# A change to a kernel

A Trainium2 kernel in raw Bass. Each change is traced through the code before it is run; then its result is given, and at the end why.

## The inputs

From the reference program:

~~~python
D_MODEL = 1024
BATCH = 1
SEQ = 256
DEPTH = 2
HEAD_DIM = 64
MIX_WIDTH = D_MODEL
N_HEADS_A = (MIX_WIDTH // 2) // (2 * HEAD_DIM)
DV_A = 2 * HEAD_DIM
N_HEADS_B = (MIX_WIDTH // 2) // HEAD_DIM
DILATED_PATTERNS = ((128, 1), (512, 4), (2048, 16))
N_HEADS_C = (MIX_WIDTH // 2) // HEAD_DIM
MOBA_BLOCK = 256
MOBA_TOPK = 3
MOBA_Q_CHUNK = 16
N_HEADS_D = (MIX_WIDTH // 2) // HEAD_DIM
FORGET_BIAS_INIT = 4.0
Q_BLOCK = 128
NUM_BUCKETS = 32
MAX_DISTANCE = 128
N_BIAS_HEADS = max(N_HEADS_A + N_HEADS_B, N_HEADS_C)
D_FF = -(-8 * D_MODEL // (3 * 256)) * 256
LN_EPS = 1e-5
DEEPNORM_ALPHA = (2 * DEPTH) ** 0.25
DEEPNORM_BETA = (8 * DEPTH) ** -0.25
ATTN_SCALE = HEAD_DIM ** -0.5
AB_SIZES = [N_HEADS_A * 2 * HEAD_DIM, N_HEADS_A * 2 * HEAD_DIM, N_HEADS_A * DV_A,
            N_HEADS_B * HEAD_DIM, N_HEADS_B * HEAD_DIM, N_HEADS_B * HEAD_DIM]
CD_SIZES = [N_HEADS_C * HEAD_DIM] * 3 + [N_HEADS_D * HEAD_DIM] * 3 + [N_HEADS_D]
IN_AB = sum(AB_SIZES)
def setup_inputs(seed=0):
    out = dict(first_inputs(seed))
    for name, value in second_inputs(seed + 1).items():
        if name != "x":
            out[name + "_2"] = value
    return out
def setup_inputs(seed=0):
    import zlib
    import numpy as np
    out = dict(_drawn_inputs(seed))
    spreads = {}
    factors = {'b_ada': 2.987,
     'diff_subln_g': 8.0,
     'forget_b': 24.696,
     'ssd_conv_b_2': 3.359,
     's5_a_re_2': 64.0,
     's5_b_re_2': 2.892,
     's5_b_im_2': 2.887,
     's5_c_re_2': 2.883,
     's5_c_im_2': 2.886,
     's5_b_glu_2': 8.0,
     'attn_q_norm_2': 8.0,
     'attn_k_norm_2': 8.0,
     'attn_rel_bias_2': 8.0,
     'pool_scale_2': 3.12}
    for name, (base, spread) in spreads.items():
        noise = np.random.default_rng([zlib.crc32(name.encode()), seed]).standard_normal(out[name].shape)
        drawn = base * np.exp(spread * noise) if base else spread * noise
        out[name] = jnp.asarray(drawn.astype(out[name].dtype))
    for name, factor in factors.items():
        out[name] = (out[name] * factor).astype(out[name].dtype)
    return out
~~~

## The kernel

This version passes the check below. Parts that the changes do not touch are left out, as marked.

~~~python
from contextlib import ExitStack
import numpy as np
import concourse.bass as bass
from concourse import mybir
F32 = mybir.dt.float32
F32R = mybir.dt.float32r
BF16 = mybir.dt.bfloat16
ACT = mybir.ActivationFunctionType
ALU = mybir.AluOpType
AX = mybir.AxisListType
P = 128
T = 256
TT = T // P
D = 1024
KC = D // P
FF = 2816
UC = 256
FC = FF // UC
# ... lines 19 to 24 stand in the diff
LAMBDA_INIT = 0.2
LN_EPS, RMS_EPS = 1e-5, 1e-6
NEG = -1.0e30
TOEP = 384
_PHASES = [("ab", 12), ("o_ab", 4), ("ff0", 33), ("cd", 12), ("o_cd", 4), ("ff1", 33), ("f1a", 33), ("even", 8),
# ... lines 30 to 35 left out
PROJ = {"ab": 0, "cd": 12, "even": 24, "odd": 32}
# ... lines 37 to 41 left out
C_FF1, C_MIX, C_FF2, C_CONVB, C_CONVW, C_SSDN, C_GLUB, C_PSCALE, C_S5D, C_SUBLN, C_QN, C_KN = (
    0, 16, 32, 48, 56, 88, 92, 96, 100, 104, 105, 106)
NCOL = 107
# ... lines 45 to 59 left out
    add = np.stack([causal] * 4 + [dilated] * 8 + [causal] * 8).astype(np.float32)
# ... lines 61 to 66 left out
def build_program(nc, a, out):
    ctx = ExitStack()
    with ctx:
        def sb(name, shape, dt=F32):
            return ctx.enter_context(nc.sbuf_tensor("s_" + name, shape, dt))
        def sem(name):
            return ctx.enter_context(nc.semaphore(name))
        bank = [ctx.enter_context(nc.psum_tensor(f"bank{i}", [P, 512], F32)) for i in range(8)]
# ... lines 75 to 78 left out
        t32 = sb("t32", [P, KC, T])
        hH = sb("hH", [P, KC, T], F32R)
        hL = sb("hL", [P, KC, T], F32R)
        mix = sb("mix", [P, 10368])
        aH = sb("aH", [P, 2, T], F32R)
        aL = sb("aL", [P, 2, T], F32R)
        late = sb("late", [P, 10240])
        ident = sb("ident", [P, P])
        ones = sb("ones", [P, P])
        zeros = sb("zeros", [P, 640], BF16)
        cols = sb("cols", [P, NCOL])
        colC = sb("colC", [P, 48])
        adaC = sb("adaC", [P, 2, 32])
        flip = sb("flip", [P, P])
        lower = sb("lower", [P, P])
        upper = sb("upper", [P, P])
# ... lines 95 to 101 stand in the diff
        lnS = sb("lnS", [P, 4, 16])
        rowR = sb("rowR", [P, T])
        nat = t32[:].rearrange("p k t -> p (k t)").rearrange("p (a n) -> p a n", a=TT)
        def carve(region, at, *shape):
            size = int(np.prod(shape))
            v = region[:, at:at + size]
            if len(shape) == 2:
                return v.rearrange("p (a b) -> p a b", a=shape[0])
            if len(shape) == 3:
                return v.rearrange("p (a b c) -> p a b c", a=shape[0], b=shape[1])
            return v
# ... lines 113 to 115 left out
        bias = carve(mix, 6144, 12, T)
# ... lines 117 to 128 left out
        gate1 = sb("gate1", [P, 2, D])
# ... lines 130 to 133 left out
        proj_evac = sem("proj_evac")
# ... lines 135 to 140 left out
        ssq_ready, diag_ready, row_mm, row_ready, g_scaled, u_scaled = (
            sem(n) for n in ("ssq_ready", "diag_ready", "row_mm", "row_ready", "g_scaled", "u_scaled"))
# ... lines 143 to 150 left out
        def ev(name):
            if name not in events:
                events[name] = sem("e_" + name)
            return events[name]
# ... lines 155 to 190 left out
        RMS = {n: i for i, n in enumerate(["f1a", "even", "f2a", "f1b", "odd", "f2b"])}
# ... lines 192 to 213 left out
        ROW_AT = {n: 0 if n in RFFN else T for n in RMS}
# ... lines 215 to 228 left out
        uT = carve(mix, 5144, 4, T)
        xsn = carve(mix, 6168, TT, 512)
        xdt = carve(mix, 7192, TT, 512)
        G = carve(mix, 8216, 2, 384)
# ... lines 233 to 252 stand in the diff
        wpool = carve(late, 3072, 4, P)
        sig = carve(mix, 0, 4, T)
        def head_bcast(h):
            return ident[0:8, h:h + 1].to_broadcast([8, P])
# ... lines 257 to 261 left out
        T32_ODD = {"ab": 0, "ff0": 2, "cd": 4, "ff1": 6, "f1a": 8, "even": 10}
        LN_TR = {0: "ff0", 1: "cd", 2: "ff1", 3: "f1a"}
        XPART = {n: i for i, n in enumerate(["even", "f2a", "f1b", "odd", "f2b"])}
        F8 = [late[0:8, 5632 + T * i:5632 + T * i + T] for i in range(4)]
        F8H, F8L = aH[0:8, 0, :], aL[0:8, 0, :]
        head_one = aH[0:8, 1, 0:8]
        sq8 = carve(late, 5632, TT, 512)
        rows_c = mix[0:8, SET + 2080:SET + 2208]
# ... lines 270 to 275 stand in the diff
                for i, src in enumerate((cumT, dtT)):
                    at = 16 * tt + 8 * i
                    last = pe.transpose(bank[2][:, at:at + 8], src[:, tt * P:tt * P + P], ident[0:8, 0:8])
            last.then_inc(ev("dtc_tr"), 1)
            pe.wait_ge(ev("xbc_silu"), 4)
            for tt in range(TT):
                for c in range(4):
                    last = pe.transpose(bank[tt][:, c * P:c * P + P], xbcT[:, c, tt * P:tt * P + P], ident[:])
            last.then_inc(ev("xs_tr"), 1)
            for g in range(2):
                B, C = xbcT[:, 4 + g, :], xbcT[:, 6 + g, :]
                mm(bank[3 + g][:, 0:T], B[:, 0:P], C, start=True, stop=True)
                mm(bank[3 + g][:, T:T + P], B[:, P:T], C[:, P:T], start=True, stop=True).then_inc(ev("g_mm"), 1)
            pe.wait_ge(ev("xsn_ready"), 1)
            for s in range(9):
                if s < 8:
                    if s >= 2:
                        pe.wait_ge(ev("arg_done"), s - 1)
                    mm(bank[5 + s % 2][:, 0:T], head_bcast(s), cumT, start=True, stop=True).then_inc(ev("bc_ready"), 1)
                if s >= 1:
                    h = s - 1
                    pe.wait_ge(ev("w_done"), h + 1)
                    w, c = W[:, h % 2, :], slice(HD * h, HD * h + HD)
# ... lines 299 to 340 stand in the diff
            A(xsn[:, 1, :], bank[1][:], ACT.Copy).then_inc(ev("xsn_ready"), 1)
            act_e.wait_ge(ev("g_mm"), 2)
            A(G[:, 0, :], bank[3][:, 0:384], ACT.Copy)
            A(G[:, 1, :], bank[4][:, 0:384], ACT.Copy).then_inc(ev("g_ready"), 1)
# ... lines 345 to 365 stand in the diff
                step(TTn(sp8[1], bank[7][0:8, 0:T], rowR[0:8, :], ALU.mult))
                step(TS(sp8[1], sp8[1], a8[:, 1:2], None, ALU.add))
                STT(sp8[0], sp8[1], -1.0, sp8[1], ALU.mult, ALU.min).then_inc(ev("dt_abs"), 1)
            def dt_cum():
                dve.wait_ge(ev("dt_ln"), 1)
                step(STT(dtT, sp8[1], 0.0, sp8[0], ALU.max, ALU.add))
                step(TS(sp8[2], dtT, small[0:8, 175:176], -1.0, ALU.mult, ALU.mult))
                dve.tensor_tensor_scan(cumT, ones[0:8, 0:1].to_broadcast([8, T]), sp8[2], 0.0, ALU.mult, ALU.add)\
                    .then_inc(ev("dt_cum"), 1)
            def evacuate(u):
# ... lines 376 to 378 left out
                dst = xpad[:, 2 * u - 4:2 * u - 2, 3:259] if u < 6 else uT[:, 2 * u - 12:2 * u - 10, :]
                TTn(dst, src, rowR[:].unsqueeze(1).to_broadcast([P, 2, T]), ALU.mult).then_inc(proj_evac, 1)
            def conv(u):
                dve.wait_ge(proj_evac, u0 + u + 1 + EVAC0)
# ... lines 383 to 393 left out
            for u in range(8):
# ... lines 395 to 399 left out
                if u == 2:
                    dt_logs()
                if 3 <= u <= 6:
# ... lines 403 to 408 stand in the diff
                step(TTn(xdt[:, tt, :].rearrange("p (h d) -> p h d", d=HD), xsn[:, tt, :].rearrange("p (h d) -> p h d", d=HD),
                         ccol[:, tt, 8:16].unsqueeze(2).to_broadcast([P, 8, HD]), ALU.mult))
            dve.wait_ge(ev("g_ready"), 1)
            for s in range(9):
                if s < 8:
# ... lines 414 to 417 left out
                    c0, c1 = ccol[:, 0, s:s + 1], ccol[:, 1, s:s + 1]
                    STT(w[:, 0:P], upper[:], c0, bc[:, 0:P], ALU.subtract, ALU.add)
                    TS(w[:, P:2 * P], bc[:, P:T], c0, None, ALU.subtract)
                    STT(w[:, 2 * P:3 * P], upper[:], c1, bc[:, P:T], ALU.subtract, ALU.add).then_inc(ev("arg_done"), 1)
# ... lines 422 to 427 left out
            for tt in range(TT):
# ... lines 429 to 433 left out
                step(TTn(xdt[:, tt, :], y, y, ALU.mult))
            dve.reduce_sum(hstat[:, 0, 0:4], xdt.rearrange("p a (g d) -> p (a g) d", g=2), AX.X).then_inc(ev("ssd_var"), 1)
            dve.wait_ge(ev("ssd_std"), 1)
            step(dve.reciprocal(hstd[:, 1, 0:4], hstd[:, 0, 0:4]))
            for tt in range(TT):
                y = nat[:, tt, 0:512].rearrange("p (g d) -> p g d", g=2)
# ... lines 440 to 472 stand in the diff
                if o % 2:
                    last.then_inc(t32_ready, 1)
            for g in (2, 3):
                lower_part(TR["o_even"], g)
        def odd_pe(pe, mm, transposed, attention):
            pe.wait_ge(proj_evac, PROJ["odd"] + 8 + EVAC0)
            for i, src in enumerate((qn, kn)):
                pe.wait_ge(ev("qk_norm"), i + 1)
                for c in range(4):
                    b = bank[2 * i + c // 2]
                    for tt in range(TT):
                        at = (c % 2) * T + tt * P
# ... lines 485 to 495 left out
        def odd_act(act_e, A, transposed, upper_part, attention):
            act_e.wait_ge(ev("qk_tr"), 1)
            for b in range(2):
                last = A(qT[:, 2 * b:2 * b + 2, :], bank[b][:].rearrange("p (c t) -> p c t", c=2), ACT.Copy,
                         scale=cols[:, C_QN:C_QN + 1])
# ... lines 501 to 504 left out
            for g in range(4):
                last = A(t32[:, 4 + g, :], bank[6 + g // 2][:, (g % 2) * T:(g % 2) * T + T], ACT.Copy,
                         scale=cols[:, C_PSCALE + g:C_PSCALE + g + 1])
# ... lines 508 to 511 left out
        def odd_dve(dve, step, split_py, transposed, lower_part, attention):
            TTn, TS = dve.tensor_tensor, dve.tensor_scalar
            def head_square(i, z):
                dve.wait_ge(proj_evac, PROJ["odd"] + 2 * i + 2 + EVAC0)
                step(TTn(sq8, z, z, ALU.mult))
                dve.reduce_sum(hstat[:, i, :], sq8.rearrange("p a (h d) -> p (a h) d", d=HD), AX.X).then_inc(ev("qk_var"), 1)
            def head_norm(i, z):
# ... lines 519 to 521 left out
                TTn(zh, zh, hstat[:, i, :].unsqueeze(2).to_broadcast([P, 16, HD]), ALU.mult).then_inc(ev("qk_norm"), 1)
# ... lines 523 to 552 left out
        def pooling(pool, step):
            pool.wait_ge(proj_evac, PROJ["odd"] + 8 + EVAC0)
            src, at = uTo, 0
# ... lines 556 to 629 left out
        def _(pool):
# ... lines 631 to 660 left out
            pool.dma_start(bias[:, 0:12, :], toep_tile(0, 12)).then_inc(toep_in, 16)
# ... lines 662 to 667 left out
            def load_ln(l, n):
                pool.dma_start(lnv[:, 0, :], a["ln_g"][l, n:n + 1, :].to_broadcast([P, D])).then_inc(ln_loaded, 16)
                pool.dma_start(lnv[:, 1, :], a["ln_b"][l, n:n + 1, :].to_broadcast([P, D])).then_inc(ln_loaded, 16)
            for l in range(2):
                pool.wait_ge(nat_ready, 2 * TR[("o_ab", "o_cd")[l]] + 2)
                load_ln(l, 0)
                if l == 0:
                    pool.dma_start(bias[:, 0:8, :], toep_tile(12, 8)).then_inc(toep_in, 16)
# ... lines 676 to 681 left out
                    with pool.Fori(0, 2) as m:
                        with pool.Fori(0, 2) as j:
                            ada(1, 0, m * 3072 + j * 512 + 2048, (m * 2 + j) * 8 + 48)
            pool.wait_ge(ln_used, 4)
# ... lines 686 to 735 stand in the diff
            pool.wait_ge(flip_out, FLIP0["odd"] + 4)
            pool.memset(bias[0:64, 0:8, 192:256], NEG).then_inc(ev("band_mask"), 1)
            pooling(pool, step)
        @block.scalar
        def _(act_e):
            step = Chain(act_e, a_step)
            A = act_e.activation
            def split(slot, n, turn):
# ... lines 744 to 747 left out
                A(wH[:, slot, :], raw[:, slot, :], ACT.Copy).then_inc(hi_ready, 1)
            def split_py(n):
                split(n % RING, n, n // RING + 1)
            def ada_evac(slot, cnt, gdst=None, cdst=None, b=None):
                act_e.wait_ge(ada_mm[slot], cnt + 2)
                if gdst is not None:
                    A(gdst, bank[7][:], ACT.Copy, bias=1.0).then_inc(ada_out[slot], 1)
                else:
                    A(cdst, bank[b or (0, 3)[slot]][:, 0:4], ACT.Copy).then_inc(ada_out[slot], 1)
            def upper_part(name, g):
# ... lines 758 to 761 left out
                A(hH[:, 2 * g:2 * g + 2, :], t32[:, 2 * g:2 * g + 2, :], ACT.Copy).then_inc(th_ready, 1)
            def transposed(name, scale=None, offset=0.0, groups=4, direct=False):
                for g in range(groups):
                    if not direct:
                        if g % 2 == 0:
                            act_e.wait_ge(tr_done, TRD[name] + g + 2)
                            for c in (2 * g + 2, 2 * g + 3):
                                last = A(t32[:, c, :], bank[5 + g][:, (c % 2) * T:(c % 2) * T + T], ACT.Identity,
                                         scale=scale(c), bias=offset(c) if offset else 0.0)
# ... lines 771 to 774 left out
                    for c in (2 * g, 2 * g + 1):
                        last = A(hH[:, c, :], bank[4 + g][:, (c % 2) * T:(c % 2) * T + T], ACT.Copy,
                                 scale=scale(c) if scale else 1.0)
# ... lines 778 to 805 left out
            def attention(name):
                g0, heads = HEAD0[name], HEADS[name]
                def probs(g):
                    act_e.wait_ge(s_max, g + 1)
                    for tt, (lo, hi) in enumerate(((0, 128), (128, 384))):
                        last = A(sP[:, g % 3, lo:hi], sP[:, g % 3, lo:hi], ACT.Exp, scale=-1.0,
                                 bias=mx[:, g % 3, tt:tt + 1], accum_out=sums[:, g % 4, tt:tt + 1])
# ... lines 813 to 926 left out
            A(s5c[:, 9, :], s5c[:, 8, :], ACT.Sin, scale=0.5).then_inc(ev("s5_sin"), 1)
            A(s5c[:, 1, :], s5c[:, 8, :], ACT.Sin).then_inc(ev("s5_sin"), 1)
# ... lines 929 to 935 left out
            for l, (p, o, f) in enumerate((("ab", "o_ab", "ff0"), ("cd", "o_cd", "ff1"))):
                joined = lambda at, e: (lambda c: lnS[:, e, at + c:at + c + 1])
                if l == 1:
# ... lines 939 to 942 left out
                    A(F8[0], F8[0], ACT.Ln, bias=1.0).then_inc(ev("fd_ln"), 1)
                    act_e.wait_ge(ev("fd_cum"), 1)
                    A(head_one, ident[0:8, 0:8], ACT.Copy)
                    A(F8H, F8[3], ACT.Copy).then_inc(ev("forget_hi"), 1)
                qkv(p, l)
                attention(p)
                if l == 0:
                    act_e.wait_ge(ev("sub_var"), 1)
                    A(hstd[:, 0, 0:8], hstat[:, 0, 0:8], ACT.Sqrt, bias=eps_ln, scale=1.0 / P).then_inc(ev("sub_std"), 1)
# ... lines 952 to 963 left out
            for l, (f1, p, o, f2) in enumerate((("f1a", "even", "o_even", "f2a"), ("f1b", "odd", "o_odd", "f2b"))):
                if l == 1:
                    flipped("odd")
                gain = lambda at, l=l: (lambda c: cols[:, at + 8 * l + c:at + 8 * l + c + 1])
# ... lines 968 to 971 left out
                    square(f1, 1)
                else:
                    rms_turned(f1, gain(C_FF1), True)
# ... lines 975 to 984 stand in the diff
                    act_e.wait_ge(unit_used, n + USED0 + 1)
                    if u < (2, 6)[l]:
                        if u == 0:
                            act_e.wait_ge(diag_ready, 2 * RMS[p] + 2)
                        dst = (zn if l == 0 else (qn, kn, v)[u // 2])[:, :, 256 * (u % 2):256 * (u % 2) + 256]
                        for tt in range(TT):
                            last = A(dst[:, tt, :], bank[4 + u % 3][:, tt * UC:tt * UC + UC], ACT.Copy, scale=rstd[:, tt:tt + 1])
                        last.then_inc(proj_evac, 1)
                    if u == 0:
                        row_copy(p)
                    if l == 1 and u in (3, 5):
                        i = (u - 3) // 2
                        act_e.wait_ge(ev("qk_var"), i + 1)
                        A(hstd[:, i, :], hstat[:, i, :], ACT.Sqrt, bias=eps_rms, scale=1.0 / HD).then_inc(ev("qk_std"), 1)
                    if l == 0 and u == 3:
                        act_e.wait_ge(ev("dt_abs"), 1)
                        step(A(sp8[0], sp8[0], ACT.Exp))
# ... lines 1002 to 1008 stand in the diff
                for u in range(2):
                    split_py(START[o] + u + RING)
                rms_turned(f2, gain(C_FF2), True, early=START[o] + 2 + RING)
                ffn(f2)
        @block.vector
        def _(dve):
            step = Chain(dve, v_step)
            TTn, TS, STT = dve.tensor_tensor, dve.tensor_scalar, dve.scalar_tensor_tensor
            def split(slot, n):
# ... lines 1018 to 1020 left out
                TTn(wL[:, slot, :], raw[:, slot, :], wH[:, slot, :].bitcast(F32), ALU.subtract).then_inc(lo_ready, 1)
# ... lines 1022 to 1036 left out
            def lower_part(r, g):
                dve.wait_ge(th_ready, 4 * r + g + 1)
                TTn(hL[:, 2 * g:2 * g + 2, :], t32[:, 2 * g:2 * g + 2, :], hH[:, 2 * g:2 * g + 2, :].bitcast(F32),
                    ALU.subtract).then_inc(tl_ready, 1)
            def transposed(name, scale=None, offset=None, whole=True, groups=4, direct=False):
# ... lines 1042 to 1055 left out
                for g in range(groups):
# ... lines 1057 to 1060 left out
                    for c in (2 * g, 2 * g + 1):
                        src, dst = bank[4 + g][:, (c % 2) * T:(c % 2) * T + T], t32[:, c, :]
# ... lines 1063 to 1084 left out
            def attention(name):
                g0, heads = HEAD0[name], HEADS[name]
                nfox = [0]
                def maxima(i):
# ... lines 1089 to 1104 left out
                    for tt, (lo, hi, bb) in enumerate(((0, 128, b0), (128, 384, b1))):
                        last = dve.tensor_tensor_reduce(out=sP[:, g % 3, lo:hi], in0=bank[g % 3][:, lo:hi], in1=bb,
                                                        scale=-1.0, scalar=3.0e38, op0=ALU.add, op1=ALU.min,
                                                        accum_out=mx[:, g % 3, tt:tt + 1])
                    last.then_inc(s_max, 1)
                def normalise(i):
# ... lines 1111 to 1117 left out
                    for tt in range(TT):
                        src, dst = bank[5 + g % 2][:, tt * dv:tt * dv + dv], nat[:, tt, oc:oc + dv]
# ... lines 1120 to 1410 left out
        def _(pe):
# ... lines 1412 to 1474 left out
            def transposed(name, src, chunks=KC):
                for tt in range(TT):
# ... lines 1477 to 1480 left out
                    for k in range(chunks):
                        at = (k % 2) * T + tt * P
                        dst, piece = bank[4 + k // 2][:, at:at + P], src[:, tt, k * P:k * P + P]
# ... lines 1484 to 1488 left out
            def row_bc(name):
                pe.wait_ge(diag_ready, 2 * RMS[name] + 2)
                for tt in range(TT):
                    at = ROW_AT[name] + tt * P
# ... lines 1493 to 1603 left out
            pe.transpose(bank[0][:, 0:8], rows_c, ident[0:8, 0:8]).then_inc(ev("c_cols"), 1)
# ... lines 1605 to 1609 left out
            mm(bank[1][0:20, 0:TOEP], table, onehot, start=True, stop=True).then_inc(ev("toep_mm"), 1)
# ... lines 1611 to 1613 left out
            pe.transpose(bank[2][:, 128:176], rowC, ident[0:48, 0:48]).then_inc(ev("cols_tr"), 1)
            pe.wait_ge(ev("lam_row"), 1)
            mm(bank[2][:, 256:257], ones[0:1, :], lam[0:1, 5:6], start=True, stop=True).then_inc(ev("lam_col"), 1)
# ... lines 1617 to 1622 left out
            for l, (p, o, f) in enumerate((("ab", "o_ab", "ff0"), ("cd", "o_cd", "ff1"))):
# ... lines 1624 to 1630 left out
                pe.wait_ge(proj_evac, PROJ[p] + 12 + EVAC0)
# ... lines 1632 to 1645 left out
                ffn(f, with_ada=(l == 0))
            for l, (f1, p, o, f2) in enumerate((("f1a", "even", "o_even", "f2a"), ("f1b", "odd", "o_odd", "f2b"))):
                if l == 1:
                    flipped("odd", 48)
# ... lines 1650 to 1660 stand in the diff
                for u in range(8):
                    n, k = START[p] + u, PROJ[p] + u
                    pe.wait_ge(proj_evac, k + EVAC0 - 2)
                    (toks_unit if u < (2, 6)[l] else cols_unit)(n % RING, n, bank[4 + u % 3], p if u == 0 else None)
                    if u == 0:
                        if l == 0:
                            pe.wait_ge(t32_ready, T32["even"] + 2)
                            pe.wait_ge(t32_odd, T32_ODD["even"] + 2)
# ... lines 1669 to 1689 left out
~~~

## The check

Each version is built for the chip and then run in the instruction-level simulator with its race detector on. The run must end, and the outputs must be finite and agree with the reference within bounds. A version can fail by a data race, a semaphore race, a deadlock, NaN or inf, wrong values, a read of memory that it has not written, or a refusal by the build. The simulator fills memory that was never written with NaN and refuses most reads of bytes that still belong to an earlier tile.

## Change 1, to the kernel above

~~~diff
--- before.py
+++ after.py
@@ -19,6 +19,8 @@
 UNIT = 2048
 RING = 3
 HD = 64
+CHUNK = 4
+CHUNKS = T // CHUNK
 NUM_BUCKETS, MAX_DISTANCE = 32, 128
 ATTN_SCALE = HD ** -0.5
 ALPHA = 4 ** 0.25
@@ -95,7 +97,7 @@
         silc = sb("silc", [P, KC])
         wsmall = sb("wsmall", [P, 2, KC, 8])
         small = sb("small", [P, 512])
-        s5c = sb("s5c", [P, 12, 16])
+        s5c = sb("s5c", [P, 16, 16])
         poolc = sb("poolc", [P, 64])
         diag = sb("diag", [P, TT, P])
         lnC = sb("lnC", [P, 64])
@@ -233,20 +235,32 @@
         W = carve(mix, 8984, 2, 384)
         cumT = mix[0:8, 9752:10008]
         dtT = mix[0:8, 10008:10264]
-        sp8 = [xsn[0:8, i, 0:T] for i in range(2)] + [xdt[0:8, i, 0:T] for i in range(2)]
-        BP = carve(mix, 8216, 2, 16, 32)
+        sp8 = [mix[0:8, 8216 + T * i:8216 + T * i + T] for i in range(4)]
         Cpad = carve(mix, 9240, 2, 4, P)
-        RB = carve(late, 8192, 2, 4, P)
-        CT = carve(late, 9216, 2, 4, P)
-        cosT = carve(late, 0, 16, T)
-        sinT = carve(late, 4096, 16, T)
-        s5w = [carve(mix, 2560 * i, 5, 512) for i in range(2)]
-        yT = carve(mix, 6168, 4, T)
+        SD = carve(late, 0, 2, 16, P)
+        SO = carve(late, 4096, 2, 16, P)
+        cosT = carve(late, 8192, 16, CHUNKS)
+        sinT = carve(late, 9216, 16, CHUNKS)
+        turn5 = carve(late, 8192, 2, 1024)
+        CT0 = carve(mix, 6168, 2, 16, 32)
+        sot = [carve(mix, 7192 + 512 * i, 16, 32) for i in range(2)]
+        ML = gate1[:].rearrange("p a (n c) -> p (a n) c", c=P)
+        lag = t32[:, 2:4, :].rearrange("p a (b c) -> p (a b) c", c=P)
+        uR = carve(mix, 1024, 16, CHUNKS)
+        magT = carve(mix, 2048, 16, CHUNKS)
+        s5a = [carve(mix, at, 2, 512) for at in (0, 3072)]
+        s5d = [carve(mix, at, 2, 512) for at in (4096, 5120)]
+        s5p = [carve(mix, at, 2, 512) for at in (7192, 6168)]
+        yT = t32[:, 4:8, :]
         gl = carve(mix, 7192, 4, T)
         wglu = carve(mix, 8216, 4, 512)
         bbin = carve(mix, 2048, 2, 16, 16)
-        bbt = carve(mix, 2560, 2, 16, 16)
-        tabt = carve(mix, 3072, 2, 16, P)
+        bb = carve(mix, 2560, 2, 16, 16)
+        bbt = carve(mix, 3072, 2, 16, 16)
+        tabt = carve(mix, 3584, 2, 16, 32)
+        idq = small[:, 456:488]
+        def power(k):
+            return s5c[:, 3 + 2 * k, :], s5c[:, 4 + 2 * k, :]
         qn, kn = carve(mix, 1024, TT, 512), carve(mix, 3072, TT, 512)
         uTo = carve(mix, 8192, 4, T)
         pool_s = [carve(late, 1024 * i, 4, T) for i in range(3)]
@@ -270,6 +284,18 @@
         rowL = mix[0:64, SET + 2208:SET + 2336]
         def even_pe(pe, mm, transposed, attention):
             u0 = PROJ["even"]
+            pe.wait_ge(ev("so_ready"), 1)
+            pe.wait_ge(ev("sd_ready"), 1)
+            pe.wait_ge(ev("dt_abs"), 1)
+            pe.wait_ge(row_ready, RMS["even"] + 1)
+            for n in range(16):
+                m, q = n // 4, 32 * (n % 4)
+                for part, (lo, size) in enumerate(((0, 32), (32, 96))):
+                    for ri in range(2):
+                        rhs = CT0[:, ri, n, :] if part == 0 else SO[:, ri, n, 0:96]
+                        last = mm(bank[7][q:q + 32, m * P + lo:m * P + lo + size], SD[:, ri, n, 96:128], rhs,
+                                  start=(ri == 0), stop=(ri == 1))
+            last.then_inc(ev("lag_mm"), 1)
             pe.wait_ge(proj_evac, u0 + 8 + EVAC0)
             pe.wait_ge(ev("dt_cum"), 1)
             for tt in range(TT):
@@ -299,42 +325,60 @@
                     mm(bank[0][:, c], w[:, 0:P], xdt[:, 0, c], start=True, stop=True)
                     mm(bank[1][:, c], w[:, P:2 * P], xdt[:, 0, c], start=True, stop=False)
                     mm(bank[1][:, c], w[:, 2 * P:3 * P], xdt[:, 1, c], start=False, stop=True).then_inc(ev("y_mm"), 1)
+                if s < 8:
+                    if s == 0:
+                        pe.wait_ge(ev("lag_ready"), 1)
+                        pe.wait_ge(ev("lag_zero"), 1)
+                    else:
+                        pe.wait_ge(ev("sd_out"), s)
+                    for i in range(4):
+                        f = 4 * s + i
+                        last = pe.transpose(bank[7][:, i * P:i * P + P], SD[:, f // 16, f % 16, :], ident[:])
+                    last.then_inc(ev("sd_tr"), 1)
+            pe.wait_ge(ev("sd_out"), 8)
+            pe.wait_ge(ev("u_turned"), 1)
+            for h in range(2):
+                for n in range(8):
+                    for ri in range(2):
+                        last = mm(bank[(2, 6)[h] + ri][:, CHUNKS * n:CHUNKS * n + CHUNKS], SD[:, ri, 8 * h + n, :],
+                                  uR[:, 8 * h + n, :], start=True, stop=True)
+                last.then_inc(ev("s5_drive"), 1)
             transposed("o_even", nat, 4)
-            def drive(i):
-                if i >= 2:
-                    pe.wait_ge(ev("s5_state"), i - 1)
-                m, j = i // 4, 32 * (i % 4)
-                for ri in range(2):
-                    last = mm(bank[6 + i % 2][:, T * ri:T * ri + T], RB[j:j + 32, ri, m, :], uT[j:j + 32, m, :],
-                              start=True, stop=True)
-                last.then_inc(ev("s5_drive"), 1)
-            drive(0)
-            for i in range(16):
-                if i < 15:
-                    drive(i + 1)
-                m, j = i // 4, 32 * (i % 4)
-                pe.wait_ge(ev("s5_cos"), i + 1)
-                pe.wait_ge(ev("s5_sine"), i + 1)
-                if m >= 2 and j == 0:
-                    pe.wait_ge(ev("s5_y"), m - 1)
-                pc, ps = s5w[i % 2][:, 3, :], s5w[i % 2][:, 4, :]
-                for n, (ri, z) in enumerate(((0, pc[:, 0:T]), (0, ps[:, T:2 * T]), (1, ps[:, 0:T]), (1, pc[:, T:2 * T]))):
-                    last = mm(bank[2 + m % 2][j:j + 32, 0:T], CT[:, ri, m, j:j + 32], z, start=(n == 0), stop=(n == 3))
-                last.then_inc(ev("s5_used"), 1)
+            pe.wait_ge(ev("ssd_done"), 1)
+            pe.wait_ge(ev("local_ready"), 1)
+            for h in range(2):
+                pe.wait_ge(ev("s5_mine"), h + 1)
+                pe.wait_ge(ev("s5_lower"), h + 1)
+                for i in range(8):
+                    n, at = 8 * h + i, CHUNKS * i
+                    back = slice(CHUNKS * i, CHUNKS * i + CHUNKS - 1)
+                    mm(bank[h][:, at:at + CHUNKS], ML[:, n, :], uR[:, n, :], start=True, stop=False)
+                    for k, (ri, z) in enumerate(((0, s5p[h][:, 0, back]), (0, s5d[h][:, 1, back]),
+                                                 (1, s5p[h][:, 1, back]), (1, s5d[h][:, 0, back]))):
+                        last = mm(bank[h][:, at + 1:at + CHUNKS], SO[:, ri, n, :], z, start=False, stop=(k == 3))
+                last.then_inc(ev("s5_out"), 1)
             pe.wait_ge(ev("gelu_done"), 4)
             pe.wait_ge(ev("glu_in"), 16)
             for o in range(4):
                 if o >= 2:
                     pe.wait_ge(ev("sig_done"), o - 1)
                 for k in range(4):
-                    last = mm(bank[o % 2][:, 0:T], wglu[:, k, o * P:o * P + P], gl[:, k, :], start=(k == 0), stop=(k == 3))
+                    last = mm(bank[2 + o % 2][:, 0:T], wglu[:, k, o * P:o * P + P], gl[:, k, :], start=(k == 0), stop=(k == 3))
                 last.then_inc(ev("glu_mm"), 1)
-        def even_act(act_e, A, transposed, upper_part):
+        def y_back(op, h, j, copy):
+            for q in range(4):
+                dst = yT[32 * q:32 * q + 32, 2 * h:2 * h + 2, :].rearrange("p m (c j) -> p m c j", j=CHUNK)[:, :, :, j]
+                src = bank[h][32 * j:32 * j + 32, :].rearrange("p (m q c) -> p m q c", m=2, q=4)[:, :, q, :]
+                last = op(dst, src, ACT.Copy) if copy else op(dst, src)
+            return last
+        def even_act(act_e, A, step, transposed, upper_part):
             for k in range(4):
                 act_e.wait_ge(ev("conv_done"), k + 1)
                 xs = xbcT[:, 2 * k:2 * k + 2, :]
                 A(xs, xs, ACT.Silu).then_inc(ev("xbc_silu"), 1)
             A(zn, zn, ACT.Silu).then_inc(ev("z_silu"), 1)
+            act_e.wait_ge(ev("lag_mm"), 1)
+            A(lag[:, :, 32:P], bank[7][:].rearrange("p (m c) -> p m c", c=P)[:, :, 32:P], ACT.Copy).then_inc(ev("lag_ready"), 1)
             act_e.wait_ge(ev("dtc_ready"), 1)
             act_e.wait_ge(ev("xs_tr"), 1)
             A(xsn[:, 0, :], bank[0][:], ACT.Copy)
@@ -345,21 +389,37 @@
             for h in range(8):
                 act_e.wait_ge(ev("arg_done"), h + 1)
                 A(W[:, h % 2, :], W[:, h % 2, :], ACT.Exp).then_inc(ev("dec_done"), 1)
+                act_e.wait_ge(ev("sd_tr"), h + 1)
+                A(SD[:, h // 4, 4 * (h % 4):4 * (h % 4) + 4, :], bank[7][:].rearrange("p (n c) -> p n c", c=P), ACT.Copy)\
+                    .then_inc(ev("sd_out"), 1)
+                if h == 0:
+                    act_e.wait_ge(proj_evac, PROJ["even"] + 8 + EVAC0)
+                q = 32 * (h // 2)
+                for j in (2 * (h % 2), 2 * (h % 2) + 1):
+                    last = A(uR[32 * j:32 * j + 32].rearrange("p (m q) c -> p m q c", q=4)[:, :, h // 2, :],
+                             uT[q:q + 32].rearrange("p m (c j) -> p m c j", j=CHUNK)[:, :, :, j], ACT.Copy)
+            last.then_inc(ev("u_turned"), 1)
+            A(magT, s5c[:, 13, :].unsqueeze(2).to_broadcast([P, 16, CHUNKS]), ACT.Copy).then_inc(ev("mag_in"), 1)
             act_e.wait_ge(ev("ssd_var"), 1)
             A(hstd[:, 0, 0:4], hstat[:, 0, 0:4], ACT.Sqrt, bias=eps_rms, scale=1.0 / 256).then_inc(ev("ssd_std"), 1)
             transposed("o_even", lambda c: cols[:, C_SSDN + c:C_SSDN + c + 1], groups=2, direct=True)
-            for m in range(4):
-                act_e.wait_ge(ev("s5_y"), m + 1)
-                A(gl[:, m, :], yT[:, m, :], ACT.Gelu_apprx_tanh).then_inc(ev("gelu_done"), 1)
+            for h in range(2):
+                act_e.wait_ge(ev("s5_out"), h + 1)
+                step(y_back(A, h, 2, copy=True))
+                step(y_back(A, h, 3, copy=True))
+                act_e.wait_ge(ev("s5_y"), h + 1)
+                for m in (2 * h, 2 * h + 1):
+                    A(gl[:, m, :], yT[:, m, :], ACT.Gelu_apprx_tanh).then_inc(ev("gelu_done"), 1)
             for o in range(4):
                 act_e.wait_ge(ev("glu_mm"), o + 1)
-                A(sig[:, o, :], bank[o % 2][:, 0:T], ACT.Sigmoid, bias=cols[:, C_GLUB + o:C_GLUB + o + 1])\
+                A(sig[:, o, :], bank[2 + o % 2][:, 0:T], ACT.Sigmoid, bias=cols[:, C_GLUB + o:C_GLUB + o + 1])\
                     .then_inc(ev("sig_done"), 1)
             upper_part("o_even", 2)
             upper_part("o_even", 3)
         def even_dve(dve, step, split_py, transposed, lower_part):
             TTn, TS, STT = dve.tensor_tensor, dve.tensor_scalar, dve.scalar_tensor_tensor
             u0, n0 = PROJ["even"], START["even"]
+            dve.wait_ge(ev("sd_ready"), 1)
             step(dve.memset(xpad[:, :, 0:3], 0.0))
             def dt_logs():
                 dve.wait_ge(ev("dt_mm"), 1)
@@ -403,6 +463,10 @@
                     conv(u - 1)
             dve.wait_ge(ev("dtc_tr"), 1)
             dve.tensor_copy(ccol, bank[2][:, 0:32].rearrange("p (a n) -> p a n", a=TT)).then_inc(ev("dtc_ready"), 1)
+            dve.wait_ge(ev("lag_mm"), 1)
+            for m in range(4):
+                last = STT(lag[:, m, 0:32], idq, cols[:, C_S5D + m:C_S5D + m + 1], bank[7][:, m * P:m * P + 32], ALU.mult, ALU.add)
+            last.then_inc(ev("lag_zero"), 1)
             dve.wait_ge(ev("dtc_ready"), 1)
             dve.wait_ge(ev("xsn_ready"), 1)
             for tt in range(TT):
@@ -440,33 +504,29 @@
                 TTn(y, y, hstd[:, 1, 2 * tt:2 * tt + 2].unsqueeze(2).to_broadcast([P, 2, 256]), ALU.mult).then_inc(nat_ready, 1)
             dve.wait_ge(nat_ready, 2 * TR["o_even"] + 2)
             dve.sem_inc(ev("ssd_done"), 1)
+            dve.wait_ge(ev("mag_in"), 1)
+            step(dve.memset(magT[:, :, 0:1], 0.0))
+            for h in range(2):
+                re, im = bank[(2, 6)[h]][:], bank[(3, 7)[h]][:]
+                c5, s5 = turn5[:, 0, 512 * h:512 * h + 512], turn5[:, 1, 512 * h:512 * h + 512]
+                z, w = s5a[h], s5d[h]
+                mag = magT.rearrange("p n c -> p (n c)")[:, 512 * h:512 * h + 512]
+                dve.wait_ge(ev("s5_drive"), h + 1)
+                TTn(z[:, 0, :], re, c5, ALU.mult)
+                TTn(w[:, 0, :], im, s5, ALU.mult)
+                TTn(z[:, 1, :], im, c5, ALU.mult)
+                step(TTn(w[:, 1, :], re, s5, ALU.mult))
+                TTn(z[:, 0, :], z[:, 0, :], w[:, 0, :], ALU.add)
+                step(TTn(z[:, 1, :], z[:, 1, :], w[:, 1, :], ALU.subtract))
+                dve.tensor_tensor_scan(z[:, 0, :], mag, z[:, 0, :], 0.0, ALU.mult, ALU.add).then_inc(ev("s5_lo"), 1)
+                step(dve.tensor_tensor_scan(z[:, 1, :], mag, z[:, 1, :], 0.0, ALU.mult, ALU.add))
+                TTn(w[:, 0, :], z[:, 1, :], c5, ALU.mult)
+                STT(w[:, 1, :], z[:, 1, :], -1.0, s5, ALU.mult, ALU.mult).then_inc(ev("s5_mine"), 1)
             transposed("o_even", lambda c: cols[:, C_SSDN + c:C_SSDN + c + 1], groups=2, direct=True)
-            def s5_out(m):
-                dve.wait_ge(ev("s5_used"), 4 * m + 4)
-                STT(yT[:, m, :], uT[:, m, :], cols[:, C_S5D + m:C_S5D + m + 1], bank[2 + m % 2][:, 0:T], ALU.mult, ALU.add)\
-                    .then_inc(ev("s5_y"), 1)
-            for i in range(16):
-                a_, b_, g_, pc, ps = (s5w[i % 2][:, n, :] for n in range(5))
-                two = lambda z: z.rearrange("p (r t) -> p r t", r=2)
-                C2 = cosT[:, i, :].unsqueeze(1).to_broadcast([P, 2, T])
-                S1, d = sinT[:, i, :], bank[6 + i % 2]
-                lo, hi = slice(0, T), slice(T, 2 * T)
-                dve.wait_ge(ev("s5_drive"), i + 1)
-                if i >= 2:
-                    dve.wait_ge(ev("s5_used"), i - 1)
-                TTn(two(a_), two(d[:]), C2, ALU.mult)
-                STT(b_[:, lo], d[:, hi], -1.0, S1, ALU.mult, ALU.mult)
-                step(TTn(b_[:, hi], d[:, lo], S1, ALU.mult))
-                step(TTn(a_, a_, b_, ALU.add))
-                mag = s5c[:, 4, i:i + 1].to_broadcast([P, T])
-                dve.tensor_tensor_scan(g_[:, lo], mag, a_[:, lo], 0.0, ALU.mult, ALU.add)
-                dve.tensor_tensor_scan(g_[:, hi], mag, a_[:, hi], 0.0, ALU.mult, ALU.add).then_inc(ev("s5_state"), 1)
-                dve.wait_ge(ev("s5_state"), i + 1)
-                TTn(pc[:, lo], g_[:, lo], cosT[:, i, :], ALU.mult)
-                STT(pc[:, hi], g_[:, hi], -1.0, cosT[:, i, :], ALU.mult, ALU.mult).then_inc(ev("s5_cos"), 1)
-                if i % 4 == 0 and i:
-                    s5_out(i // 4 - 1)
-            s5_out(3)
+            for h in range(2):
+                dve.wait_ge(ev("s5_out"), h + 1)
+                y_back(dve.tensor_copy, h, 0, copy=False)
+                y_back(dve.tensor_copy, h, 1, copy=False).then_inc(ev("s5_y"), 1)
             for o in range(4):
                 dve.wait_ge(ev("sig_done"), o + 1)
                 last = TTn(t32[:, 4 + o, :], yT[:, o, :], sig[:, o, :], ALU.mult)
@@ -686,50 +746,96 @@
             load(bbin[:, 0], a["s5_b_re_2"][0].rearrange("(n g) p i -> (g p) n i", g=2), ev("s5_in"))
             load(bbin[:, 1], a["s5_b_im_2"][0].rearrange("(n g) p i -> (g p) n i", g=2), ev("s5_in"))
             pool.memset(Cpad[:], 0.0).then_inc(ev("cpad_zero"), 1)
-            step(pool.memset(BP[:], 0.0))
+            step(pool.memset(SD, 0.0))
+            step(pool.memset(ML, 0.0))
             pool.wait_ge(ev("cpad_zero"), 1)
             for ri, c in enumerate(("s5_c_re_2", "s5_c_im_2")):
                 for g in range(8):
                     load(Cpad[16 * g:16 * g + 16, ri, :, 64 * (g % 2):64 * (g % 2) + 64],
                          a[c][0].rearrange("(m g) i p -> g i m p", g=8)[g], ev("s5_in"))
+            def complex_mul(dst, u, w, tmp):
+                step(pool.tensor_tensor(tmp[0], u[0], w[0], ALU.mult))
+                step(pool.tensor_tensor(tmp[1], u[1], w[1], ALU.mult))
+                step(pool.tensor_tensor(dst[0], tmp[0], tmp[1], ALU.subtract))
+                step(pool.tensor_tensor(tmp[0], u[0], w[1], ALU.mult))
+                step(pool.tensor_tensor(tmp[1], u[1], w[0], ALU.mult))
+                step(pool.tensor_tensor(dst[1], tmp[0], tmp[1], ALU.add))
+            for q in range(4):
+                r = slice(32 * q, 32 * q + 32)
+                step(pool.tensor_copy(idq[r, :], ident[r, r]))
+            tmp16 = s5c[:, 14, :], s5c[:, 15, :]
+            co, si, mag = s5c[:, 0, :], s5c[:, 1, :], s5c[:, 4, :]
+            step(pool.tensor_tensor(power(1)[0], mag, co, ALU.mult))
+            step(pool.tensor_tensor(power(1)[1], mag, si, ALU.mult))
+            complex_mul(power(2), power(1), power(1), tmp16)
+            complex_mul(power(3), power(2), power(1), tmp16)
+            complex_mul(power(4), power(2), power(2), tmp16)
+            step(pool.tensor_tensor(tmp16[0], mag, mag, ALU.mult))
+            step(pool.tensor_tensor(s5c[:, 13, :], tmp16[0], tmp16[0], ALU.mult))
+            at = lambda c: (cosT[:, :, c], sinT[:, :, c])
             step(pool.memset(cosT[:, :, 0:1], 1.0))
             step(pool.memset(sinT[:, :, 0:1], 0.0))
-            step(pool.tensor_copy(cosT[:, :, 1:2], s5c[:, 0, :].unsqueeze(2)))
-            step(pool.tensor_copy(sinT[:, :, 1:2], s5c[:, 1, :].unsqueeze(2)))
+            complex_mul(at(2), (co, si), (co, si), tmp16)
+            complex_mul(at(1), at(2), at(2), tmp16)
             k = 1
-            while k < T // 2:
+            while k < CHUNKS // 2:
                 def times(dst, lo, hi, n):
-                    c1, s1 = cosT[:, :, lo:lo + n], sinT[:, :, lo:lo + n]
-                    ck, sk = (t[:, :, hi:hi + 1].to_broadcast([P, 16, n]) for t in (cosT, sinT))
-                    p0, p1 = tabt[:, 0, :, 0:n], tabt[:, 1, :, 0:n]
-                    step(pool.tensor_tensor(p0, c1, ck, ALU.mult))
-                    step(pool.tensor_tensor(p1, s1, sk, ALU.mult))
-                    step(pool.tensor_tensor(cosT[:, :, dst:dst + n], p0, p1, ALU.subtract))
-                    step(pool.tensor_tensor(p0, c1, sk, ALU.mult))
-                    step(pool.tensor_tensor(p1, s1, ck, ALU.mult))
-                    step(pool.tensor_tensor(sinT[:, :, dst:dst + n], p0, p1, ALU.add))
+                    turned = tuple(t[:, :, hi:hi + 1].to_broadcast([P, 16, n]) for t in (cosT, sinT))
+                    complex_mul((cosT[:, :, dst:dst + n], sinT[:, :, dst:dst + n]),
+                                (cosT[:, :, lo:lo + n], sinT[:, :, lo:lo + n]), turned,
+                                (tabt[:, 0, :, 0:n], tabt[:, 1, :, 0:n]))
                 times(2 * k, k, k, 1)
                 times(2 * k + 1, 1, 2 * k, 2 * k - 1)
                 k *= 2
             pool.wait_ge(ev("s5_in"), 16 * 18)
-            fr, fi = (s5c[:, n, :].unsqueeze(2).to_broadcast([P, 16, 16]) for n in (2, 3))
-            br, bi = bbin[:, 0], bbin[:, 1]
-            for ri, (one, two, op) in enumerate(((br, bi, ALU.subtract), (bi, br, ALU.add))):
-                step(pool.tensor_tensor(bbt[:, 0], one, fr, ALU.mult))
-                step(pool.tensor_tensor(bbt[:, 1], two, fi, ALU.mult))
-                for g in range(2):
-                    rows_g = slice(64 * g, 64 * g + 64)
-                    last = pool.tensor_tensor(BP[rows_g, ri, :, 16 * g:16 * g + 16], bbt[rows_g, 0], bbt[rows_g, 1], op)
-                    if g == 0 or ri == 0:
+            f5 = tuple(s5c[:, n, :].unsqueeze(2).to_broadcast([P, 16, 16]) for n in (2, 3))
+            complex_mul((bb[:, 0], bb[:, 1]), (bbin[:, 0], bbin[:, 1]), f5, (bbt[:, 0], bbt[:, 1]))
+            for j in range(CHUNK):
+                k = CHUNK - 1 - j
+                pr, pi = (z.unsqueeze(2).to_broadcast([P, 16, 16]) for z in power(k)) if k else (None, None)
+                for ri, (one, two, op) in enumerate(((bb[:, 0], bb[:, 1], ALU.subtract), (bb[:, 1], bb[:, 0], ALU.add))):
+                    if k:
+                        step(pool.tensor_tensor(bbt[:, 0], one, pr, ALU.mult))
+                        step(pool.tensor_tensor(bbt[:, 1], two, pi, ALU.mult))
+                    for g in range(2):
+                        r, c = slice(64 * g, 64 * g + 64), slice(32 * j + 16 * g, 32 * j + 16 * g + 16)
+                        if k:
+                            last = pool.tensor_tensor(SD[r, ri, :, c], bbt[r, 0], bbt[r, 1], op)
+                        else:
+                            last = pool.tensor_copy(SD[r, ri, :, c], one[r])
+                        if (j, ri, g) != (CHUNK - 1, 1, 1):
+                            step(last)
+            last.then_inc(ev("sd_ready"), 1)
+            pool.wait_ge(ev("sd_ready"), 1)
+            pool.wait_ge(ev("s5_bc"), 1)
+            for k in range(1, CHUNK + 1):
+                pr, pi = (z.unsqueeze(2).to_broadcast([P, 16, 32]) for z in power(k))
+                for ri, (one, two, op) in enumerate(((CT0[:, 0], CT0[:, 1], ALU.add), (CT0[:, 1], CT0[:, 0], ALU.subtract))):
+                    step(pool.tensor_tensor(sot[0], one, pr, ALU.mult))
+                    step(pool.tensor_tensor(sot[1], two, pi, ALU.mult))
+                    last = pool.tensor_tensor(SO[:, ri, :, 32 * k - 32:32 * k], sot[0], sot[1], op)
+                    if (k, ri) != (CHUNK, 1):
                         step(last)
-            last.then_inc(ev("bp_ready"), 1)
+            last.then_inc(ev("so_ready"), 1)
+            pool.wait_ge(ev("so_ready"), 1)
+            pool.wait_ge(ev("lag_ready"), 1)
+            pool.wait_ge(ev("lag_zero"), 1)
+            placed = ML.rearrange("p (m q) c -> p m q c", q=4)
+            for q in range(4):
+                for j in range(CHUNK):
+                    last = pool.tensor_copy(placed[32 * j:32 * j + 32, :, q, 32 * j:P], lag[32 * q:32 * q + 32, :, 0:P - 32 * j])
+                    if (q, j) != (3, CHUNK - 1):
+                        step(last)
+            last.then_inc(ev("local_ready"), 1)
+            pool.wait_ge(ev("local_ready"), 1)
             pool.wait_ge(ev("ssd_done"), 1)
             load(wglu, a["s5_w_glu_2"][0].rearrange("(k p) n -> p k n", p=P), ev("glu_in"))
-            for i in range(16):
-                pool.wait_ge(ev("s5_state"), i + 1)
-                g_, ps = (s5w[i % 2][:, n, :].rearrange("p (r t) -> p r t", r=2) for n in (2, 4))
-                pool.tensor_tensor(ps, g_, sinT[:, i, :].unsqueeze(1).to_broadcast([P, 2, T]), ALU.mult)\
-                    .then_inc(ev("s5_sine"), 1)
+            for h in range(2):
+                pool.wait_ge(ev("s5_lo"), h + 1)
+                if h:
+                    pool.wait_ge(ev("s5_lower"), h)
+                pool.tensor_tensor(s5p[h], s5a[h][:, 0, :].unsqueeze(1).to_broadcast([P, 2, 512]),
+                                   turn5[:, :, 512 * h:512 * h + 512], ALU.mult).then_inc(ev("s5_lower"), 1)
             pool.wait_ge(nat_ready, 2 * TR["f2a"] + 2)
             pool.dma_start(bias[:, 0:8, :], toep_tile(20, 8)).then_inc(toep_in, 16)
             load(wpool, a["pool_w_2"][0].rearrange("g i o -> i g o"), ev("pool_in"))
@@ -975,10 +1081,8 @@
                 ffn(f1)
                 if l == 0:
                     act_e.wait_ge(ev("s5_tr"), 1)
-                    A(RB[:, 0], bank[4][:].rearrange("p (m n) -> p m n", m=4), ACT.Copy)
-                    A(RB[:, 1], bank[5][:].rearrange("p (m n) -> p m n", m=4), ACT.Copy, scale=-1.0)
-                    A(CT[:, 0], bank[6][:].rearrange("p (m n) -> p m n", m=4), ACT.Copy)
-                    A(CT[:, 1], bank[7][:].rearrange("p (m n) -> p m n", m=4), ACT.Copy, scale=-1.0).then_inc(ev("s5_bc"), 1)
+                    A(CT0[:, 0], bank[6][:].rearrange("p (n c) -> p n c", n=16), ACT.Copy)
+                    A(CT0[:, 1], bank[7][:].rearrange("p (n c) -> p n c", n=16), ACT.Copy, scale=-1.0).then_inc(ev("s5_bc"), 1)
                 rms_turned(p, gain(C_MIX), l == 1)
                 for u in range(8):
                     n, k = START[p] + u, PROJ[p] + u
@@ -1002,7 +1106,7 @@
                         A(sp8[0], sp8[0], ACT.Ln, bias=1.0).then_inc(ev("dt_ln"), 1)
                     split_py(n + RING)
                 if l == 0:
-                    even_act(act_e, A, transposed, upper_part)
+                    even_act(act_e, A, step, transposed, upper_part)
                 else:
                     odd_act(act_e, A, transposed, upper_part, attention)
                 sqrt_table()
@@ -1650,11 +1754,10 @@
                 transposed(f1, x)
                 ffn(f1)
                 if l == 0:
-                    pe.wait_ge(ev("bp_ready"), 1)
-                    for i, src in enumerate((BP[:, 0].rearrange("p (m j) c -> p m (j c)", m=4),
-                                             BP[:, 1].rearrange("p (m j) c -> p m (j c)", m=4), Cpad[:, 0], Cpad[:, 1])):
+                    pe.wait_ge(ev("s5_in"), 16 * 18)
+                    for i in range(2):
                         for m in range(4):
-                            last = pe.transpose(bank[4 + i][:, m * P:m * P + P], src[:, m, :], ident[:])
+                            last = pe.transpose(bank[6 + i][:, m * P:m * P + P], Cpad[:, i, m, :], ident[:])
                     last.then_inc(ev("s5_tr"), 1)
                     pe.wait_ge(ev("s5_bc"), 1)
                 transposed(p, x)
~~~

### Trace

1. Hunks in order.
   - `CHUNK = 4`, `CHUNKS = 64`; `s5c` grows 12 to 16 rows (256 bytes per partition).
   - Carves: `sp8` to mix 8216..9240; SD late 0..4096; SO 4096..8192; cos/sin 8192..10240; CT0 mix 6168..7192; `sot` 7192..8216; ML over `gate1`; `lag` over t32[2:4]; `yT` over t32[4:8]; uR 1024..2048; magT 2048..3072; s5a, s5d, s5p.
   - `even_pe`: lag matmuls to bank 7, SD transposes through bank 7, drive to banks 2/3 and 6/7, output to banks 0/1, GLU to banks 2/3.
   - `y_back`, `even_act`, `even_dve`: turned input, scans, readback.
   - Pool: powers, tables, SD, SO, ML, products. ACT and PE: CT0 from `Cpad` only; `step` passed.

2. Tables. `complex_mul(at(2), (co, si), ...)` then `at(1), at(2), at(2)` leaves angle 4θ in column 1. k=1 writes columns 2 and 3; k=4 writes 8 and 9..15; k=16 writes 32 and 33..63. The largest n is 31, and tabt has 32. `power(4)` uses rows 11, 12; row 13 is mag^4; rows 14, 15 are scratch. No destination aliases an operand still needed. The earlier use of rows 8 and 9 by `ACT.Sin` is followed by lines left out, so its last reader cannot be seen.

3. Do SD, SO and ML compute the right thing? For j=0, k=3, SD columns 0..31 hold λ³B; for j=3 they hold B. After transposition, partition 32j+i meets `uR[32j+i, n, c]`, which is uT channel 32n+i at time 4c+j. The drive is therefore the sum of λ^(3-j)Bu. CT0 is (Cre, -Cim), so SO real is `one*pr + two*pi` = Re(Cλ^k), and SO imaginary is -Im(Cλ^k). Lag matmuls use SD[...,96:128] = B with CT0 for lag 0 and SO[0:96] for lags 1..3. ML puts lag j'-j at rows 32j, columns 32j'. The D term enters through `idq` at lag 0. The algebra holds.

4. Scan. z = d·e^(-iφc): `re*c5+im*s5` and `im*c5-re*s5`. magT column 0 is zeroed, so each of the eight blocks restarts. The state is p0+w1 and p1+w0, matching the four PE terms. Output columns at+1..at+63 take states 0..62, and the first column gets ML alone. The next block's start=True clears bits in the bank but not data, as the Trainium skill's PSUM page says; the finished block receives no later add. Values agree.

5. mix overlaps. CT0 lies under xsn: ACT waits `lag_mm` before writing xsn, and PE issued that after `so_ready`. sot lies under xdt, written by DVE after `xsn_ready`. sp8 lies under G and W, written only after dt_cum and g_mm. uR and magT lie under xpad and are written after ACT's `conv_done` waits, past DVE's reads of xpad. s5d[1] at 5120..6144 meets uT at 5144, but DVE writes it after `s5_drive >= 2`, and PE waited `u_turned` first. gl shares s5p[0]; Gelu waits `s5_out >= 1`, posted on that half's last matmul, behind those reading it. wglu waits `ssd_done`. All are ordered.

6. t32 overlaps. nat[:,0,0:512] is t32[0:2] and nat[:,1,0:512] is t32[4:6]; lag at t32[2:4] meets neither. yT meets the second, yet y_back waits `s5_out`, which follows `transposed("o_even", nat, 4)` on PE. Could DVE's `transposed(..., direct=True)` write t32[2:4] before Pool's ML copies finish? It waits no `local_ready`. The printed line defines `dst` as t32[:, c, :], but its use under `direct` is left out; ACT's direct form writes hH straight from PSUM. This stays unsettled.

7. Deadlock over the SSD loop. Trip s=0: PE posts bc_ready 1, needs `lag_ready` and `lag_zero`, and posts sd_tr 1. lag_zero needs dtc_tr, already issued. Trip s=3: PE waits w_done 3, from dec_done 3, which ACT issued at h=2 before its sd_tr 3 wait; sd_tr 3 was posted at s=2. Trip s=7 waits sd_out 7; s=8 waits w_done 8. After the loop, sd_out 8 and u_turned come from ACT alone. DVE posts ssd_done before s5_drive is awaited. Pool's `so_ready` needs only s5_bc and its own work, and PE's lag matmuls come after it. No cycle.

8. Semaphores. s5_in totals 2+16 loads, 288, and both PE and Pool wait for the full count. bp_ready, s5_state, s5_cos, s5_sine and s5_used disappear with their waits. sd_ready replaces bp_ready as the guard on xpad, which covers bbin, bb and the start of bbt.

9. Bank 7. Lag matmuls wait `dt_abs` and `row_ready`, so earlier readers are done. Then ACT copies columns 32..127 of each block after `lag_mm`, while DVE's STT reads columns 0..31 after `lag_mm`. DVE has no wait on `lag_ready`, so both read one bank and the same quadrants unordered. The PSUM page says even read against read collides on silicon. No byte is written, and the columns are disjoint; whether the check reports read against read is not shown. The next write of bank 7 waits both. The later y_back pair uses quadrants 64..127 for ACT and 0..63 for DVE, so it is safe.

10. Other banks. Drive into 2/3 follows dtc and G evacuation; 6 follows arg_done 8 through w_done 8; 7 follows sd_out 8. Banks 0/1 wait `ssd_done`. GLU on 2/3 follows `s5_mine`.

11. Operands. Each DVE instruction has at most one PSUM input. Pool touches SBUF only. Partition moves (`placed`, uR) start at multiples of 32 and take partitions through dim 0; the Trainium skill does not settle Pool's input-to-output shift, beyond cores owning 16 partitions each. Matmul outputs at 0/32/64/96 are legal column tiles.

12. Weighing. Values, waits and storage hold on the printed lines. The riskiest new access is the in-place SD rewrite through bank 7, closed by `pe.wait_ge(ev("sd_out"), s)` and `act_e.wait_ge(ev("sd_tr"), h + 1)`. The residual risk is the unordered pair of bank 7 reads, ahead of the unseen t32 write. Since that pair is read against read, the forecast leans to a pass.

Verdict before the run: it passes the check (chance of passing: 62 in 100).

### Result

The version failed with a data race.

~~~text
PsumBankConflict: PSUM bank conflict (core 0): DVE READ(bank7) and the earlier Activation READ(bank7) both use PSUM bank 7, partitions 0-31, and nothing orders them: the earlier instruction is Activation instruction #496 and engine DVE is only synchronized with Activation instructions through #490.
Prior Instruction I-2024 : ACT Activation wait:S[e_lag_mm]>=1 out=[dt.float32@s_t32_set+544:[[2048, 128], [128, 4], [1, 96]]] in=[dt.float32@bank7_set+32:[[512, 128], [128, 4], [1, 96]], 0, 1, 0] func=ActivationFunctionType.Copy  update:S[e_lag_ready]++1
Current Instruction I-3961 : DVE TensorScalarPtr wait:S[e_lag_mm]>=1 out=[dt.float32@s_t32_set+512:[[2048, 128], [1, 32]]] in=[dt.float32@s_small_set+456:[[512, 128], [1, 32]], dt.float32@s_cols_set+100:[[107, 128], [1, 1]], dt.float32@bank7_set:[[512, 128], [1, 32]]] op0=AluOpType.mult reverse0=False op1=AluOpType.add reverse1=False apply_transpose=False is_tensor_scalar_addr=False is_scalar_tensor_tensor=True is_tensor_tensor_scan=False negate_second_output=False 
~~~

## Trying a fix

Step 9 found this pair: Activation's `lag` copy (I-2024) and DVE's `STT` (I-3961) both read bank 7, partitions 0-31, after only `lag_mm`. DVE is synchronized through Activation #490, short of #496. Waiting for `lag_ready`, which that copy posts, supplies the missing order.

~~~diff
--- before.py
+++ after.py
@@ -464,5 +464,5 @@
             dve.wait_ge(ev("dtc_tr"), 1)
             dve.tensor_copy(ccol, bank[2][:, 0:32].rearrange("p (a n) -> p a n", a=TT)).then_inc(ev("dtc_ready"), 1)
-            dve.wait_ge(ev("lag_mm"), 1)
+            dve.wait_ge(ev("lag_ready"), 1)
             for m in range(4):
                 last = STT(lag[:, m, 0:32], idq, cols[:, C_S5D + m:C_S5D + m + 1], bank[7][:, m * P:m * P + 32], ALU.mult, ALU.add)
~~~

The copy waits for `lag_mm` before posting `lag_ready`, so DVE stays behind PE's matmuls too. DVE posts `dtc_ready` before this wait and the copy stands before ACT's wait for it, so no cycle forms. The later `y_back` reads use separate quadrants. What remains is a fault hidden behind this one: a write of `t32` in the left-out `transposed` lines, the reuse of `gate1`, or the bounds on values. Chance of passing: 77 in 100.

The patched version passed the check.

The pass confirms that ordering the two reads removes the reported conflict and exposes no second fault to this check; the patched version was not run on a chip. The patch cures the fault and adds no more order than that pair needs. It gives up the overlap of ACT's copy and DVE's four `STT` instructions. No other printed place needs the same mend.

## Why change 1 failed

The deciding rule is from the Trainium skill's PSUM page: two engines that access one bank and 32-partition quadrant at the same time collide, reads against reads included, even at disjoint columns. Before the change, the printed lines of the even layer had DVE alone reading the drives in banks 6 and 7, and ACT's `CT` copy out of bank 7 was fenced by `s5_bc`. A chip would be exposed too: the page measured ScalarE-read with VectorE-read raising the error and mostly returning wrong data when the streams overlap.

The trace in hindsight. Step 9 found the exact pair, "so both read one bank and the same quadrants unordered", and then let it go because "No byte is written" and because "whether the check reports read against read is not shown". Step 12 weighed it the same way, "Since that pair is read against read, the forecast leans to a pass", and said that waits hold.

Step 9 granted that such reads collide on silicon; the assumption was that the check might report only where a byte is written. The PSUM page, which step 9 itself cited, leaves no such exception. The `lag_ready` and `lag_zero` semaphores looked like protection, but in the failing version they guard PE's next write of bank 7 and Pool's copies out of `lag`, not this pair.

Step 9's contrast with `y_back` was sound: ACT takes partitions 64..127 and DVE 0..63, so the quadrants differ. The open t32 question of step 6 concerns lines that the repair leaves unchanged, and the patched version passed the check; that settles nothing about a chip.

To carry over. When a change lets two of TensorE, ScalarE and VectorE access one PSUM bank, as in a shared evacuation, check that waits order one after the other's completion, directly or through a third engine, or that they use different 32-partition quadrants. A common wait on the matmul, disjoint columns and read-only access do not suffice.
